# A change to a kernel

A Trainium2 kernel in raw Bass. Each change is traced through the code before it is run; then its result is given, and at the end why.

## The inputs

From the reference program:

~~~python
D_MODEL = 1024
BATCH = 1
SEQ = 256
DEPTH = 2
HEAD_DIM = 64
A_HEADS = 8
B_HEADS = 4
C_HEADS = 4
A_WIDTH = A_HEADS * HEAD_DIM
B_WIDTH = B_HEADS * HEAD_DIM
C_WIDTH = C_HEADS * HEAD_DIM
MIX_WIDTH = A_WIDTH + B_WIDTH + C_WIDTH
MOBA_BLOCK = 256
MOBA_TOPK = 3
MOBA_QCHUNK = 128
RET_CHUNK = 256
MLSTM_CHUNK = 128
PAD_MULT = 256
CONV_K = 4
RMS_EPS = 1e-6
HEAD_NORM_EPS = 1e-5
ROPE_BASE = 10000.0
SPLIT_SIZES = [A_WIDTH] * 4 + [B_WIDTH] * 4 + [C_WIDTH] * 5 + [C_HEADS, C_HEADS]
N_IN = sum(SPLIT_SIZES)
CTX_LEN = 256
GRID_W = 64
NA_HEADS = 6
NA_WIN_H = 8
NA_WIN_W = 16
NA_QBLK_W = 16
NA_KBLK_W = NA_QBLK_W + NA_WIN_W
SW_HEADS = 6
SW_KV_HEADS = 2
SW_WINDOW = 128
SW_BLOCK = 128
CONV_DIM = 256
CONV_WIDTH = 31
D_FF = 2816
EPS = 1e-6
NEG_INF = -1e30
N_BRANCH = 3
N_MOD = 9
A_DIM = NA_HEADS * HEAD_DIM
B_Q_DIM = SW_HEADS * HEAD_DIM
B_KV_DIM = SW_KV_HEADS * HEAD_DIM
IN_DIM = 3 * A_DIM + B_Q_DIM + 2 * B_KV_DIM + 2 * CONV_DIM + N_BRANCH * D_MODEL
def setup_inputs(seed=0):
    out = dict(first_inputs(seed))
    for name, value in second_inputs(seed + 1).items():
        if name != "x":
            out[name + "_2"] = value
    return out
def setup_inputs(seed=0):
    import zlib
    import numpy as np
    out = dict(_drawn_inputs(seed))
    spreads = {}
    factors = {'conv_b': 4.732,
     'ret_norm_w': 5.351,
     'mlstm_norm_w': 6.667,
     'b_gate_2': 8.0,
     'na_rpb_2': 8.0,
     'sw_sink_2': 8.0,
     'conv_dw_b_2': 6.837,
     'conv_ln_g_2': 3.577,
     'conv_ln_b_2': 8.0}
    for name, (base, spread) in spreads.items():
        noise = np.random.default_rng([zlib.crc32(name.encode()), seed]).standard_normal(out[name].shape)
        drawn = base * np.exp(spread * noise) if base else spread * noise
        out[name] = __import__('jax').numpy.asarray(drawn.astype(out[name].dtype))
    for name, factor in factors.items():
        out[name] = (out[name] * factor).astype(out[name].dtype)
    return out
~~~

## The kernel

This version passes the check below. Parts that the changes do not touch are left out, as marked.

~~~python
import concourse.bass as bass
from concourse import mybir
DEPTH = 2
D = 1024
NR = 5
NS = 3
HELD = 3
PARTS = ((0, 6), (6, 8), (14, 8))
DENSE_BANKS = (0, 1, 2)
X_, C_ = 0, 1
NORMS = ((0, X_), (1, X_), (3, C_), (2, X_), (3, X_), (4, C_), (4, X_), (5, C_), (5, X_), (6, C_), (6, X_), (7, C_),
         (7, X_), (8, X_), (9, X_))
class Unit:
    def __init__(self, src, mode, buf, stage, kb, first, last):
        self.src, self.mode, self.buf, self.stage, self.kb = src, mode, buf, stage, kb
        self.first, self.last = first, last
        self.kt = src[3]
# ... lines 18 to 21 left out
class Tile:
    def __init__(self, kind, l, i, bank, before, c0, n):
        self.kind, self.l, self.i, self.bank, self.before, self.c0, self.n = kind, l, i, bank, before, c0, n
        self.halves = range(c0 // 256, (c0 + n + 255) // 256)
        self.cols = slice(c0, c0 + n)
def mix(**steps):
    out = []
    for name, n in steps.items():
        if name == "D":
            n *= 2
        out += [((2 * i + 1) / (2 * n), name) for i in range(n)]
# ... lines 33 to 39 stand in the diff
            bank = DENSE_BANKS[turn[0] % len(DENSE_BANKS)]
            turn[0] += 1
        T.append(Tile(kind, l, i, bank, in_bank.get(bank), c0, n))
        in_bank[bank] = len(T) - 1
        return len(T) - 1
    def unit(src, mode, buf, stage, kb=0, first=True, last=True):
        U.append(Unit(src, mode, buf, stage, kb, first, last))
        return len(U) - 1
# ... lines 48 to 52 left out
    def feat(w, l, c0, nt, kind, buf, stage, n, i0=0, halves=None):
        us = [(unit((w, l, 0, 8, ((c0 + 128 * i, c0 + 128 * i + 128),)), "f", buf, stage), kind, l, i0 + i) for i in range(nt)]
        if halves:
            passes(us, halves)
        else:
            for u in us:
                passes([u], ((0, n),))
    def tokm(w, l, cols, kts, kind, buf, stage, nq, banks=None):
        ts = [tile(kind, l, q, sum(b - a for a, b in cols), banks and banks[q]) for q in range(nq)]
        k = 0
# ... lines 63 to 70 stand in the diff
    for l in range(DEPTH):
        order += ["0"] + (NORM if l else ["S", "S", "N", "H", "H"] + NORM[1:])
        feat("w_in", l, 3072, 4, "cp", "H1", l, 256)
        tokm("w_in", l, ((3584, 3840), (4352, 4360)), (3, 3, 2), "vcg", "H1", l, 2)
        order += mix(D=7)
        if l == 0:
            order += ["K"]
        feat("w_in", l, 2048, 4, "pj", "H1", l, 256, 12)
        tokm("w_in", l, ((3840, 4096), (2560, 2816)), (2, 2, 2, 2), "cobv", "H1", l, 2)
        order += mix(D=8, M=8, E=5)
        feat("w_in", l, 2816, 2, "silu", "H1", l, 256, 16)
        order += mix(D=2, M=2, T=2)
# ... lines 83 to 95 stand in the diff
    BORDER = ["("]
    BORDER += ["D", "V", "N", "D", "N", "V"]
    BORDER += ["D", "H", "N", "N", "D", "S", "N", "V"]
    BORDER += ["D", "H", "N", "N", "D", "N", "V"]
    BORDER += ["D", "N", "N", "S", "N", "H", "D", "N"]
    BORDER += ["D", "N", "N", "S", "D", "V", "N", "N"]
    BORDER += ["D", "N", "V", "D", "N", "N"]
    BORDER += ["D", "V", "N", "D"] + [")"] + ["D"] * 4
    def ffn(f, l, name, n, w, before, after):
# ... lines 105 to 123 left out
        return mix(D=nd - before - after, E=w) if w else mix(D=nd - before - after)
    def mixer(l, last, norm):
# ... lines 126 to 154 left out
        nu = 6 if last else 7
# ... lines 156 to 196 left out
        S[e].closes = True
# ... lines 198 to 206 left out
    for name in order:
        if name in "()":
            by_hand = name == "("
        elif name in "01":
# ... lines 211 to 213 left out
        else:
            if name == "N":
                if norm % 10 == 0 and not by_hand:
                    until("V", n["D"] // 2)
# ... lines 218 to 221 left out
            if name == "D" and not by_hand:
                e = n["D"] // 2
                if n["D"] % 2:
                    until("H", due[e + 1])
                    until("V", e)
                else:
# ... lines 228 to 234 stand in the diff
    def inc(self, *name):
        self.n += 1
        self.value[name] = self.n
        return self.sem, 1
    def same(self, *name):
        self.value[name] = self.n
    def at(self, *name):
        if not self.sealed:
            return self.sem, 0
        return self.sem, self.value[name]
# ... lines 245 to 247 left out
    def wait_ge(self, sem, value):
        if value > self.had.get(sem.name, 0):
            self.e.wait_ge(sem, value)
            self.had[sem.name] = value
class Counting:
    def then_inc(self, *a):
        return self
# ... lines 255 to 257 left out
    scalar_tensor_tensor = tensor_reduce = reciprocal = bn_stats = bn_aggr = memset = dma_start = op
def program(nc, t, out):
    f32 = mybir.dt.float32
    f32r = mybir.dt.float32r
# ... lines 262 to 268 stand in the diff
    RAW = sb("RAW", [128, NR, 1024])
    WH = sb("WH", [128, NS, 1024], f32r)
    WL = sb("WL", [128, NS, 1024], f32r)
    CST = sb("CST", [128, 5 * 128 + 64])
    IDN, TRI, ROT, CAU, CAT = (CST[:, 128 * i:128 * i + 128] for i in range(5))
# ... lines 274 to 278 left out
    MR = sb("MR", [128, 2, 16])
    MOD = sb("MOD", [128, DEPTH, 9, 8, 2])
# ... lines 281 to 283 left out
    def at(name, off, shape, d=f32):
        return nc.alloc_sbuf_tensor_at(name, shape, d, offset=R0 + int(off * K))
# ... lines 286 to 295 left out
    FT = at("FT", 64, [128, 2, 512])
    CB = at("CB", 106, [128, 2, 1024])
    AR = at("AR", 114, [128, 2, 1024])
    JK = at("JK", 81.5, [128, 1024], mybir.dt.bfloat16)
    PJ = at("PJ", 16, [128, 24, 256])
    VA = at("VA", 40, [128, 2, 512])
    VB = at("VB", 44, [128, 2, 256])
    VC = at("VC", 46, [128, 2, 4, 66])
    CO = at("CO", 48.25, [128, 2, 256])
# ... lines 305 to 317 stand in the diff
    YT = at("YT", 92.5, [128, 512])
    HC = at("HC", 95.5, [128, 512])
    MA = at("MA", 97.5, [128, 192])
    NU1 = at("NU1", 98.25, [128, 264])
# ... lines 322 to 324 left out
    HN = at("HN", 105.25, [128, 2, 80])
# ... lines 326 to 328 left out
    QB = at("QB", 56, [128, 4, 512])
# ... lines 330 to 333 left out
    CV = at("CV", 108.5, [128, 2, 512])
# ... lines 335 to 346 left out
    PS = [nc.alloc_psum_tensor(f"PS{i}", [128, 512], f32) for i in range(8)]
# ... lines 348 to 351 left out
    pd, ad, vd, gd = (signal(f"dense_{e}") for e in ("pe", "act", "dve", "pool"))
    pn, an, vn, gn = (signal(f"norm_{e}") for e in ("pe", "act", "dve", "pool"))
    pm, am, vm, gm = (signal(f"mlstm_{e}") for e in ("pe", "act", "dve", "pool"))
    pr, ar, vr, gr = (signal(f"ret_{e}") for e in ("pe", "act", "dve", "pool"))
    pa, aa, va = (signal(f"att1_{e}") for e in ("pe", "act", "dve"))
# ... lines 357 to 364 left out
    d_cst, d_x2, d_cs2, d_one, d_rpb, d_bm, d_cb, d_out = (
# ... lines 366 to 373 left out
    def half(x, h):
        return x[64 * (h % 2):64 * (h % 2) + 64]
    def heads(x, w):
        return x.rearrange("p (h d) -> p h d", d=w)
    def slot(j):
        return j - max(j0 for j0, _ in PARTS if j0 <= j)
    SHIFT = {3: 0, 4: 3, 5: 6, 6: 0, 7: 3, 8: 6}
    IF = MA[:, 0:16].rearrange("p (a b) -> p a b", b=8)
    F_, I_ = IF[:, :, 4:8], IF[:, :, 0:4]
    m8 = lambda i: MA[:, 16 + 8 * i:24 + 8 * i].rearrange("p (a b) -> p a b", b=4)
    LS, T1, T2, BB, RR, UU, NU_, WI, EM, DN = (m8(i) for i in range(10))
# ... lines 385 to 390 stand in the diff
        return (2, 2) if x >= 2 else (0, 4)
    def tensor_program(e):
        q = Waits(e)
        def mm(o, l, r, start=True, stop=True):
            return e.matmul(o, l, r, start=start, stop=stop)
        def released(d):
# ... lines 397 to 402 stand in the diff
            if kind in ("vcg", "cp", "cobv", "pj", "va", "qa", "v2", "qb", "ua", "ub", "gt0", "gt1", "gt2"):
                q.wait_ge(*ad.at("ev", d))
            if kind not in ("cp", "cobv", "pj", "va", "qa", "v2", "qb", "ua", "ub", "gt0", "gt1", "gt2"):
                q.wait_ge(*vd.at("ev", d))
        def operand(un, k, halves):
            l, kk = un.stage, un.kb + k
            if un.buf == "H1":
                q.wait_ge(*vn.at("h", l, kk, 0))
                return H1H[:, kk, :], H1L[:, kk, :]
            if un.buf == "H":
# ... lines 413 to 419 left out
            if un.buf == "Y1":
                if kk < 4:
                    q.wait_ge(*va.at("y", l, kk))
                elif kk < 6:
                    q.wait_ge(*vr.at("y", l, kk - 4))
# ... lines 425 to 494 left out
        def mlstm():
            P = PS[3]
            for l in range(DEPTH):
# ... lines 498 to 564 left out
                for i in range(2):
                    q.wait_ge(*vm.at("hn", l))
                    if i:
                        q.wait_ge(*vm.at("yt", l, 0))
# ... lines 569 to 573 left out
        def retention():
            PO = PS[7]
            for l in range(DEPTH):
                for i in range(4):
                    P = PS[4 + i % 2]
                    q.wait_ge(*ad.at("pj", l, 12 + i))
                    if i >= 2:
                        q.wait_ge(*vr.at("rt", l, i - 2))
                    mm(P[:, 0:256], ROT, PJ[:, 12 + i, :]).then_inc(*pr.inc("ro", l, i))
                    yield
                for h in range(5):
                    if h < 4:
                        P = PS[4 + h % 2]
                        q.wait_ge(*vr.at("ro", l, 3))
                        if h >= 2:
                            q.wait_ge(*vr.at("sc", l, h - 2))
                        kk, qq = half(PJ, h)[:, 14 + h // 2, :], half(PJ, h)[:, 12 + h // 2, :]
                        mm(P[:, 0:256], kk[:, 0:128], qq[:, 0:256])
                        mm(P[:, 256:384], kk[:, 128:256], qq[:, 128:256]).then_inc(*pr.inc("sc", l, h))
                    if h > 0:
                        g = h - 1
                        q.wait_ge(*vr.at("sc", l, g))
# ... lines 596 to 598 left out
                        S = PR[:, g % 2, :]
                        mm(PO[:, 64 * g:64 * g + 64], S[:, 0:128], vv(0))
                        mm(PO[:, 256 + 64 * g:320 + 64 * g], S[:, 128:256], vv(0), True, False)
                        mm(PO[:, 256 + 64 * g:320 + 64 * g], S[:, 256:384], vv(1), False, True).then_inc(
# ... lines 603 to 606 left out
                for i in range(2):
                    P = PS[4 + i]
                    q.wait_ge(*vr.at("hn", l))
                    for x in range(2):
                        c = 256 * x + 128 * i
                        y = e.transpose(P[:, 128 * x:128 * x + 128], YT[:, c:c + 128], IDN)
# ... lines 613 to 664 stand in the diff
                jobs = jobs2(l)
                n = len(jobs)
                for br in range(2):
                    for i in range(n + 2):
                        if i < n:
                            p, x = jobs[i]
                            if i or br:
                                q.wait_ge(*ab.at("exp", l, *((br, i - 1, 1) if i else (0, n - 1, 1))))
# ... lines 673 to 682 left out
                            k0, kt = keys2(x)
# ... lines 684 to 688 left out
                        if 0 <= j < n:
                            for a in range(2):
                                q.wait_ge(*vb.at("n", l, br, j, a))
                                if j or br:
                                    q.wait_ge(*ab.at("pt", l, *((br, j - 1, a) if j else (0, n - 1, a))))
# ... lines 694 to 698 left out
                        if 0 <= j < n and jobs[j][1] % 2:
                            p, x = jobs[j]
                            k0, kt = keys2(x)
# ... lines 702 to 705 left out
                            for y in range(kt):
                                q.wait_ge(*ad.at("v2", l, k0 + y))
# ... lines 708 to 746 left out
        return dict(D=dense(), N=norm(), M=mlstm(), T=retention(), A=attention1(), B=attention2(), P=rope(), L=lnorm())
    def scalar_program(e):
        q = Waits(e)
        def af(o, i, f, scale=1.0, bias=0.0, acc=None):
            if acc is None:
                return e.activation(o, i, f, bias=bias, scale=scale)
            return e.activation(o, i, f, bias=bias, scale=scale, accum_out=acc)
# ... lines 754 to 771 left out
        def evictions():
            silu = [0]
            for e_ in S:
                un = U[e_.u]
                for d in e_.tiles if un.last else ():
# ... lines 777 to 838 left out
                    elif x.kind in ("gt0", "gt1", "gt2"):
# ... lines 840 to 844 left out
                        af(MG[:, i % 4, 0:n], P[:, 0:n], ACT.Tanh, scale=0.5,
                           bias=ST2[:, 216 + 8 * br + i:217 + 8 * br + i]).then_inc(*ad.inc("ev", d))
# ... lines 847 to 857 left out
        def norm():
            for j, s in NORMS:
# ... lines 860 to 874 left out
                for k in range(8):
# ... lines 876 to 881 left out
                    else:
                        q.wait_ge(*vw.at("mod", (j - 3) // 3, SHIFT[j]))
                        af(H[:, k, c], NT[:, k % 2, c], ACT.Identity,
                           bias=MOD[:, (j - 3) // 3, SHIFT[j], k, s:s + 1]).then_inc(*an.inc("h", j, k, s))
                    yield
        def mlstm():
            for l in range(DEPTH):
# ... lines 889 to 899 left out
                for c in range(2):
# ... lines 901 to 903 left out
                    q.wait_ge(*vm.at("nu", l, c))
                    if c:
                        q.wait_ge(*pm.at("tp", l, 0))
                    for h in range(4):
                        i = af(MI[:, 1, 128 * h:128 * h + 128], MJ[:, 0, 128 * h:128 * h + 128], ACT.Exp,
                               bias=NU_[:, c, h:h + 1])
                    i.then_inc(*am.inc("w", l, c))
                    q.wait_ge(*vm.at("mt", l, c))
                    af(EM[:, c, :], DN[:, c, :], ACT.Exp, scale=-1.0).then_inc(*am.inc("em", l, c))
                    if c:
                        q.wait_ge(*vm.at("wi0", l))
                        af(WI[:, c, :], WI[:, c, :], ACT.Exp).then_inc(*am.inc("wi", l))
# ... lines 916 to 918 left out
                    af(MI[:, 0, :], PS[3][:, :], ACT.Copy).then_inc(*am.inc("pt", l, c))
                    yield
                    yield
                    if c == 0:
                        q.wait_ge(*vm.at("ws0", l))
                        af(WS, WS, ACT.Exp).then_inc(*am.inc("ws", l))
# ... lines 925 to 931 left out
                for i in range(2):
                    q.wait_ge(*vm.at("yt", l, i))
                    af(YH1[:, 6 + i, :], TM1[:, i, 256:512], ACT.Copy).then_inc(*am.inc("yh", l, i))
                    yield
        def retention():
            for l in range(DEPTH):
                for _ in range(15):
                    yield
                for i in range(2):
                    q.wait_ge(*vr.at("yt", l, i))
# ... lines 942 to 971 stand in the diff
                jobs = jobs2(l)
                n = len(jobs)
                for br in range(2):
                    for i in range(n + 2):
                        j = i - 1
                        if 0 <= j < n:
                            x = jobs[j][1]
                            kt = keys2(x)[1]
                            c = slice(128 * (x % 2), 128 * (x % 2) + 128)
                            for a in range(2):
# ... lines 982 to 984 left out
                                af(PT2[:, a, 0:kt, c], heads(PS[6 + a][:, 0:128 * kt], 128), ACT.Copy).then_inc(
                                    *ab.inc("pt", l, br, j, a))
                        if i < n:
                            p, x = jobs[i]
                            nk = 128 * keys2(x)[1]
                            for a in range(2):
# ... lines 991 to 994 left out
                                af(P2[:, 2 * (i % 2) + a, 0:nk], PS[4 + a][:, 0:nk], ACT.Exp, bias=ST2[:, g:g + 1],
                                   acc=ST2[:, 64 + g:65 + g]).then_inc(*ab.inc("exp", l, br, i, a))
                                if br:
                                    y = 192 + 2 * i + a
                                    af(ST2[:, y:y + 1], vec("sink", 6 * l + p + 3 * a), ACT.Exp, bias=ST2[:, g:g + 1]).then_inc(
                                        *ab.inc("sink", l, i, a))
                        j = i - 2
                        if 0 <= j < n and jobs[j][1] % 2:
# ... lines 1003 to 1005 left out
                            af(YH2[:, 3 * br + p, c], PS[3][:, 0:256], ACT.Copy).then_inc(*ab.inc("yh", l, br, j))
                        yield
        def lnorm():
            for l in range(DEPTH):
                nt = 2 if l == DEPTH - 1 else 4
                for x in range(nt):
                    yield
                    yield
                    for i in range(2):
                        V = LT[:, 1, 256 + 128 * i:384 + 128 * i]
# ... lines 1016 to 1028 left out
    def vector_program(e):
        q = Waits(e)
        def tt(o, a, b, op):
            return e.tensor_tensor(out=o, in0=a, in1=b, op=op)
        def ts(o, a, s1, s2, op0, op1):
            if op1 is None:
                return e.tensor_scalar(o, a, s1, None, op0)
            return e.tensor_scalar(o, a, s1, s2, op0, op1)
        def stt(o, a, s, b, op0, op1, acc=None):
            if acc is None:
                return e.scalar_tensor_tensor(out=o, in0=a, scalar=s, in1=b, op0=op0, op1=op1)
            return e.scalar_tensor_tensor(out=o, in0=a, scalar=s, in1=b, op0=op0, op1=op1, accum_out=acc)
        def rmax(o, i, neg):
            return e.tensor_reduce(o, i, AX.X, ALU.max, negate=neg)
# ... lines 1043 to 1055 left out
        def evictions():
            silu = [0]
            for e_ in S:
                un = U[e_.u]
                for d in e_.tiles if un.last else ():
# ... lines 1061 to 1084 left out
                    elif x.kind == "ga":
                        f, F = un.stage - 3, FT[:, i % 2, x.cols]
# ... lines 1087 to 1090 left out
                    elif x.kind == "gb":
                        f, F = un.stage - 3, FT[:, i % 2, x.cols]
# ... lines 1093 to 1116 left out
                    elif x.kind == "ub":
                        V = UT[:, 2, 0:n]
# ... lines 1119 to 1194 left out
        def head_norm(x, sig, l, src, dst, ready):
            S, A, V, R = HN[:, x, 0:48], HN[:, x, 48:64], HN[:, x, 64:72], HN[:, x, 72:80]
# ... lines 1197 to 1217 left out
        def mlstm():
            P = PS[3]
            for l in range(DEPTH):
                for i in range(4):
                    A = PJ[:, 20 + i, :]
# ... lines 1223 to 1334 left out
                for i in range(2):
                    V = TM1[:, i, 256:512]
                    q.wait_ge(*pm.at("y", l, i))
                    q.wait_ge(*vd.at("pj", l, 18 + i))
                    q.wait_ge(*vm.at("nw", l))
                    stt(V, PJ[:, 18 + i, :], SM[:, 34 + i:35 + i], P[:, 0:256], ALU.mult, ALU.mult).then_inc(*vm.inc("yt", l, i))
                    q.wait_ge(*am.at("yh", l, i))
                    tt(YL1[:, 6 + i, :], V, YH1[:, 6 + i, :].bitcast(f32), ALU.subtract).then_inc(*vm.inc("y", l, i))
                    yield
        def retention():
            PO = PS[7]
            for l in range(DEPTH):
                q.wait_ge(d_one, 48)
                ts(SM[:, 32:34], vec("ret_norm_w", 2 * l, 2), 0.5, None, ALU.mult, None).then_inc(*vr.inc("nw", l))
                for i in range(4):
                    P, A = PS[4 + i % 2], PJ[:, 12 + i, :]
                    q.wait_ge(*pr.at("ro", l, i))
                    if i:
                        q.wait_ge(*vr.at("ro", l, i - 1))
                    tt(RT[:, :], P[:, 0:256], CS1[:, 1, :], ALU.mult).then_inc(*vr.inc("rt", l, i))
                    tt(A, A, CS1[:, 0, :], ALU.mult).then_inc(*vr.inc("rc", l, i))
                    q.wait_ge(*vr.at("rc", l, i))
                    tt(A, A, RT[:, :], ALU.add).then_inc(*vr.inc("ro", l, i))
                    yield
                for h in range(5):
                    if h < 4:
# ... lines 1361 to 1363 left out
                        tt(PR[:, h % 2, :], PS[4 + h % 2][:, 0:384], DT[:, h, :], ALU.mult).then_inc(*vr.inc("sc", l, h))
# ... lines 1365 to 1368 left out
                for i in range(2):
                    q.wait_ge(*pr.at("y", l, i))
                    q.wait_ge(*vd.at("pj", l, 16 + i))
                    q.wait_ge(*vr.at("nw", l))
                    if i:
                        q.wait_ge(*vr.at("y", l, 0))
                    stt(RT[:, :], PJ[:, 16 + i, :], SM[:, 32 + i:33 + i], PS[4 + i][:, 0:256], ALU.mult, ALU.mult).then_inc(
                        *vr.inc("yt", l, i))
                    q.wait_ge(*ar.at("yh", l, i))
# ... lines 1378 to 1420 stand in the diff
                jobs = jobs2(l)
                n = len(jobs)
                for br in range(2):
                    for i in range(n + 2):
                        j = i - 1
                        if 0 <= j < n:
                            g = 2 * (n * br + j)
                            Z, Y = ST2[:, 64 + g:66 + g], ST2[:, 128 + g:130 + g]
                            if br:
                                q.wait_ge(*ab.at("sink", l, j, 1))
                                tt(Z, Z, ST2[:, 192 + 2 * j:194 + 2 * j], ALU.add).then_inc(*vb.inc("z", l, j))
                                q.wait_ge(*vb.at("z", l, j))
                            else:
                                q.wait_ge(*ab.at("exp", l, br, j, 1))
                            e.reciprocal(Y, Z).then_inc(*vb.inc("r", l, br, j))
                            q.wait_ge(*vb.at("r", l, br, j))
                            nk = 128 * keys2(jobs[j][1])[1]
                            for a in range(2):
                                P = P2[:, 2 * (j % 2) + a, 0:nk]
                                ts(P, P, Y[:, a:a + 1], None, ALU.mult, None).then_inc(*vb.inc("n", l, br, j, a))
                        if i < n:
                            p, x = jobs[i]
                            nk = 128 * keys2(x)[1]
                            q.wait_ge(*pb.at("s", l, br, i))
                            for a in range(2):
                                P = PS[4 + a]
                                if x < 2 and br == 0:
                                    q.wait_ge(*vk.at("bm", l))
                                    tt(P[:, 0:256], P[:, 0:256], BM[:, x, 2 * p + a, :], ALU.add).then_inc(*vb.inc("b", l, br, i, a))
                                elif x < 2:
                                    c = slice(128, 256) if x == 0 else slice(0, 128)
                                    tt(P[:, c], P[:, c], CAU if x == 0 else CAT, ALU.add).then_inc(*vb.inc("b", l, br, i, a))
                            for a in range(2):
                                P, g = PS[4 + a], 2 * (n * br + i) + a
                                M = ST2[:, g:g + 1]
                                if x < 2:
                                    q.wait_ge(*vb.at("b", l, br, i, a))
                                rmax(M, P[:, 0:nk], True).then_inc(*vb.inc("m" if br == 0 else "m0", l, br, i, a))
                            for a in range(2 if br else 0):
                                g, h = 2 * (n * br + i) + a, p + 3 * a
                                M = ST2[:, g:g + 1]
                                q.wait_ge(*vb.at("m0", l, br, i, a))
                                ts(M, M, SM[:, 56 + h:57 + h], None, ALU.min, None).then_inc(*vb.inc("m", l, br, i, a))
# ... lines 1464 to 1471 left out
        def rope():
            for l in range(DEPTH):
                q.wait_ge(d_cs2, 16)
                for i in range(4):
                    A, V = QB[:, i, 0:256], RT2[:, :]
# ... lines 1477 to 1484 left out
        def conv():
            for l in range(DEPTH):
                n = 256 if l == DEPTH - 1 else 512
                for j in range(31):
                    for i in range(2):
                        A = CV[:, i, 0:n].rearrange("p (s n) -> p s n", n=256)
# ... lines 1491 to 1537 left out
        def ada():
            for l in range(DEPTH):
# ... lines 1540 to 1542 left out
                for i in range(9):
                    both = l == 0 or i < 5
                    M = MR[:, i % 2, :]
                    for k in range(8):
# ... lines 1547 to 1552 left out
                        A = AR[:, y % 2, :]
# ... lines 1554 to 1590 left out
        return dict(S=splits(), N=norm(), M=mlstm(), T=retention(), A=attention1(), B=attention2(), P=rope(), C=conv(),
                    L=lnorm(), E=ada(), K=misc(), V=evictions())
    def pool_program(e):
        q = Waits(e)
        def tt(o, a, b, op):
            return e.tensor_tensor(out=o, in0=a, in1=b, op=op)
# ... lines 1597 to 1636 left out
        def mlstm():
            for l in range(DEPTH):
# ... lines 1639 to 1641 left out
                tt(HN[:, 1, 72:80], HN[:, 1, 64:72], MHALF[:, 0:8], ALU.pow).then_inc(*gm.inc("pow", l))
                for _ in range(5):
                    yield
        def retention():
            for l in range(DEPTH):
                for _ in range(12):
                    yield
                q.wait_ge(*vr.at("var", l))
                tt(HN[:, 0, 72:80], HN[:, 0, 64:72], MHALF[:, 0:8], ALU.pow).then_inc(*gr.inc("pow", l))
                for _ in range(5):
                    yield
        def lnorm():
            for l in range(DEPTH):
                for x in range(2 if l == DEPTH - 1 else 4):
                    q.wait_ge(*vl.at("var", l, x))
                    tt(SM[:, 24:25], SM[:, 16:17], MHALF[:, 0:1], ALU.pow).then_inc(*gl.inc("pow", l, x))
# ... lines 1658 to 1660 left out
        def ada():
# ... lines 1662 to 1668 left out
            for l in range(DEPTH):
# ... lines 1670 to 1674 left out
                load(72 * l)
                for x in range(72):
                    if x < 71:
                        load(72 * l + x + 1)
# ... lines 1679 to 1685 stand in the diff
                e.dma_start(scr[l, :, :], bass.AP(tensor=t["rpb"].tensor, offset=2790 * l, ap=[[0, 64], [1, 2790]])).then_inc(
                    d_rpb, 16)
            yield
            for l in range(DEPTH):
                q.wait_ge(d_rpb, 32)
# ... lines 1691 to 1746 left out
def constants():
# ... lines 1748 to 1765 left out
    alibi = np.where(k <= q, -(q - k).astype(f), f(-1e32)).astype(f)
    lg = np.log(f(1.0) - np.exp2(f(-5.0) - np.arange(4, dtype=f))).astype(f)
    dec = np.zeros((128, 4, 384), f)
    for h in range(4):
        d = (np.arange(256)[None, :] - i[:, None]).astype(f)
        full = np.where(d >= 0, np.exp((lg[h] * np.maximum(d, f(0.0))).astype(f)), f(0.0)).astype(f) * f(0.125)
        dec[:, h, 0:256] = full
        dec[:, h, 256:384] = full[:, 0:128]
    pos = np.arange(256, dtype=f)
    th = (f(1.0) / (f(10000.0) ** np.linspace(0.0, 1.0, 32, dtype=f))).astype(f)
    ang = (pos[:, None] * th[None, :]).astype(f).T
    cs1 = np.stack([np.tile(np.cos(ang), (4, 1)), np.tile(np.sin(ang), (4, 1))], axis=1).astype(f)
    inv = (f(10000.0) ** (-np.arange(16, dtype=f) / f(16))).astype(f)
# ... lines 1779 to 1784 stand in the diff
    import concourse.bacc as _bacc
    from concourse import mybir as _mybir
    from concourse.bass_utils import run_bass_kernel_spmd as _run
    nc = _bacc.Bacc("TRN2", target_bir_lowering=False, num_devices=1)
    a = {n: _np.asarray(v) for n, v in inputs.items()}
# ... lines 1790 to 1804 left out
    for u, un in enumerate(units):
        name, l, k0, kt, cols = un.src
# ... lines 1807 to 1822 left out
~~~

## The check

Each version is built for the chip and then run in the instruction-level simulator with its race detector on. The run must end, and the outputs must be finite and agree with the reference within bounds. A version can fail by a data race, a semaphore race, a deadlock, NaN or inf, wrong values, a read of memory that it has not written, or a refusal by the build. The simulator fills memory that was never written with NaN and refuses most reads of bytes that still belong to an earlier tile.

## Change 1, to the kernel above

~~~diff
--- before.py
+++ after.py
@@ -33,7 +33,7 @@
     return [name for _, name in sorted(out, key=lambda x: x[0])]
 def plan():
     U, S, T, order = [], [], [], []
-    in_bank, ropes = {}, {}
+    in_bank, ropes, att = {}, {}, {}
     turn = [0]
     def tile(kind, l, i, n, bank=None, c0=0):
         if bank is None:
@@ -63,8 +63,8 @@
         for kt in kts:
             S.append(Step(unit((w, l, k, kt, cols), "t", buf, stage, k, k == 0, k + kt == 8), 0, nq, ts))
             k += kt
-    def pairs(w, l, k0, kt, kind, buf, stage, kb, n):
-        for i in range(0, 8, 2):
+    def pairs(w, l, k0, kt, kind, buf, stage, kb, n, i0=0, nu=4):
+        for i in range(i0, i0 + 2 * nu, 2):
             S.append(Step(unit((w, l, k0, kt, ((128 * i, 128 * i + 256),)), "f", buf, stage, kb), 0, n,
                           [tile(kind, l, i, n), tile(kind, l, i + 1, n)]))
     NORM = ["N"] * 10
@@ -83,13 +83,22 @@
         feat("w_in", l, 0, 8, "pj", "H1", l, 256, 0)
         tokm("w_in", l, ((1024, 1536),), (2, 2, 2, 2), "va", "H1", l, 2)
         order += mix(D=12, M=14, T=15, E=6)
-        feat("w_in", l, 1536, 4, "silu", "H1", l, 256, 8)
-        order += mix(D=4, A=6, M=4)
+        def heads(i, n):
+            for j in range(i, i + n):
+                if j >= 2:
+                    att[l, j - 2] = T[tile("att", l, j - 2, 256)]
+            return ["A"] * n
+        feat("w_in", l, 1536, 2, "silu", "H1", l, 256, 8)
+        order += mix(D=2, M=2) + heads(0, 1)
+        feat("w_in", l, 1792, 2, "silu", "H1", l, 256, 10)
+        order += mix(D=2, M=2) + heads(1, 1)
         feat("w_in", l, 4096, 2, "silu", "H1", l, 256, 18)
-        order += mix(D=2, A=3, M=2) + ["F", "M", "M"]
-        pairs("w_out", l, 4, 4, "o1", "Y1", l, 4, 256)
-        order += mix(D=4, A=6, E=2)
-        order += mix(A=5)
+        order += mix(D=2, M=2) + ["M", "M"] + heads(2, 1)
+        pairs("w_out", l, 4, 4, "o1", "Y1", l, 4, 256, 0, 2)
+        order += mix(D=1, E=1) + heads(3, 1) + mix(D=1)
+        order += heads(4, 1)
+        pairs("w_out", l, 4, 4, "o1", "Y1", l, 4, 256, 4, 2)
+        order += mix(D=2, E=1) + heads(5, 1)
         pairs("w_out", l, 0, 4, "o0", "Y1", l, 0, 256)
         order += mix(D=4, N=10) if l else mix(D=4)
     order += NORM
@@ -228,7 +237,7 @@
                     until("S", due[e])
                     until("V", e - lag)
     order = out + ["V"] * (len(S) - n["V"])
-    return U, S, T, order, ropes
+    return U, S, T, order, ropes, att
 class Signal:
     def __init__(self, nc, name):
         self.sem, self.n, self.value, self.sealed = nc.alloc_semaphore("s_" + name), 0, {}, False
@@ -262,7 +271,7 @@
     ALU = mybir.AluOpType
     ACT = mybir.ActivationFunctionType
     AX = mybir.AxisListType
-    U, S, T, order, ROPE = plan()
+    U, S, T, order, ROPE, ATT = plan()
     NU = len(U)
     sb = lambda n, s, d=f32: nc.alloc_sbuf_tensor(n, s, d)
     X = sb("X", [128, 8, 512])
@@ -305,13 +314,12 @@
     YH1 = at("YH1", 50.25, [128, 8, 256], f32r)
     YL1 = at("YL1", 58.25, [128, 8, 256], f32r)
     DT = at("DT", 66.25, [128, 4, 384])
-    ALI = at("ALI", 72.25, [128, 2, 256])
+    ALI = at("ALI", 72.25, [128, 384])
     CS1 = at("CS1", 74.25, [128, 2, 256])
     CP = at("CP", 76.25, [128, 4, 260])
     ST1 = at("ST1", 80.5, [128, 256])
-    P1 = at("P1", 92.5, [128, 2, 256])
-    PT1 = at("PT1", 83.5, [128, 2, 256])
-    O1 = at("O1", 85.5, [128, 2, 2, 128])
+    P1 = at("P1", 92.5, [128, 2, 384])
+    PT1 = at("PT1", 83.5, [128, 2, 384])
     TM1 = at("TM1", 87.5, [128, 2, 512])
     RT = at("RT", 91.5, [128, 256])
     PR = at("PR", 92.5, [128, 2, 384])
@@ -385,6 +393,7 @@
     BL, MS, WS, MX, RHO = (m8(10 + i)[:, 0, :] for i in range(5))
     NUM = NU1[:, 0:260].rearrange("p (h d) -> p h d", d=65)
     SC0, KT, STT = MI, MK[:, 0:256], MK
+    ROWS1 = (slice(0, 128), slice(128, 384))
     def jobs2(l):
         return [(p, x) for p in range(3) for x in range(2 if l == DEPTH - 1 else 4)]
     def keys2(x):
@@ -397,6 +406,9 @@
             if d is None:
                 return
             kind = T[d].kind
+            if kind == "att":
+                q.wait_ge(*va.at("yt", T[d].l, T[d].i))
+                return
             if kind == "rope":
                 q.wait_ge(*vp.at("rt", T[d].l, T[d].i))
                 return
@@ -613,52 +625,42 @@
                     y.then_inc(*pr.inc("y", l, i))
                     yield
         def attention1():
-            LAG, NB = 2, 2
-            for l in range(DEPTH):
-                jobs = [(h, x) for h in range(8) for x in range(2)]
-                for i in range(16 + 2 * LAG):
-                    if i < 16:
-                        h, x = jobs[i]
-                        nk = 128 * (x + 1)
-                        P = PS[4 + 3 * (i % 2)][:, 0:nk]
-                        if i < 2:
+            for l in range(DEPTH):
+                for i in range(6):
+                    j = i - 2
+                    if j >= 0:
+                        d = ATT[l, j]
+                        released(d.before)
+                        P = PS[d.bank]
+                        for y in range(2):
+                            q.wait_ge(*ad.at("va", l, y))
+                            for a in range(2):
+                                q.wait_ge(*aa.at("pt", l, j, a))
+                                c = 128 * j + 64 * a
+                                z = mm(P[64 * a:64 * a + 64, 128 * y:256], VA[:, y, c:c + 64],
+                                       PT1[:, a, 0:256] if y == 0 else PT1[:, a, 256:384], y == 0, y == 1)
+                        z.then_inc(*pa.inc("v", l, j))
+                    if i < 4:
+                        if i:
+                            q.wait_ge(*aa.at("exp", l, i - 1, 1, 1))
+                        else:
                             q.wait_ge(*vr.at("yt", l, 1))
-                        else:
-                            q.wait_ge(*aa.at("exp", l, i - 2))
-                        q.wait_ge(*ad.at("pj", l, h // 2))
-                        q.wait_ge(*ad.at("pj", l, 4 + h // 2))
-                        mm(P, half(PJ, h)[:, h // 2, 128 * x:128 * x + 128], half(PJ, h)[:, 4 + h // 2, 0:nk]).then_inc(
-                            *pa.inc("s", l, i))
-                    j = i - LAG
-                    if 0 <= j < 16:
-                        P = PS[5]
-                        q.wait_ge(*aa.at("exp", l, j))
-                        if j:
-                            q.wait_ge(*aa.at("pt", l, j - 1))
-                        for x in range(jobs[j][1] + 1):
-                            y = e.transpose(P[:, 128 * x:128 * x + 128], P1[:, j % NB, 128 * x:128 * x + 128], IDN)
-                        y.then_inc(*pa.inc("t", l, j))
-                    j = i - 2 * LAG
-                    if 0 <= j < 16:
-                        h = jobs[j][0]
-                        P = PS[6][:, 64 * (j % 4):64 * (j % 4) + 64]
-                        q.wait_ge(*aa.at("pt", l, j))
-                        if j and j % 4 == 0:
-                            q.wait_ge(*va.at("yt", l, j // 4 - 1))
-                        elif j:
-                            q.wait_ge(*va.at("o", l, j - 1))
-                        kt = jobs[j][1] + 1
-                        for x in range(kt):
-                            q.wait_ge(*ad.at("va", l, x))
-                            y = mm(P, PT1[:, j % NB, 128 * x:128 * x + 128], VA[:, x, 64 * h:64 * h + 64], x == 0, x == kt - 1)
-                        y.then_inc(*pa.inc("v", l, j))
-                        if j % 4 == 3:
-                            y = j // 4
-                            P = PS[6][:, 256:512]
-                            q.wait_ge(*va.at("o", l, j))
-                            for x in range(2):
-                                i_ = e.transpose(P[:, 128 * x:128 * x + 128], O1[:, y % 2, x, :], IDN)
-                            i_.then_inc(*pa.inc("y", l, y))
+                        q.wait_ge(*ad.at("pj", l, i))
+                        q.wait_ge(*ad.at("pj", l, 4 + i))
+                        for x in range(2):
+                            for a in range(2):
+                                z = mm(PS[4 + 3 * a][:, ROWS1[x]], half(PJ, a)[:, i, 128 * x:128 * x + 128],
+                                       half(PJ, a)[:, 4 + i, 0:128 * (x + 1)])
+                        z.then_inc(*pa.inc("s", l, i))
+                    j = i - 1
+                    if 0 <= j < 4:
+                        for a in range(2):
+                            q.wait_ge(*va.at("n", l, j, a))
+                            if j:
+                                q.wait_ge(*aa.at("pt", l, j - 1, a))
+                            for y in range(3):
+                                z = e.transpose(PS[5 + a][:, 128 * y:128 * y + 128], P1[:, a, 128 * y:128 * y + 128], IDN)
+                            z.then_inc(*pa.inc("t", l, j, a))
                     yield
         def attention2():
             for l in range(DEPTH):
@@ -942,30 +944,28 @@
                     af(YH1[:, 4 + i, :], RT[:, :], ACT.Copy).then_inc(*ar.inc("yh", l, i))
                     yield
         def attention1():
-            LAG, NB = 2, 2
-            for l in range(DEPTH):
-                for i in range(16 + 2 * LAG):
-                    if i < 16:
-                        nk = 128 * (i % 2 + 1)
-                        P = PS[4 + 3 * (i % 2)][:, 0:nk]
-                        q.wait_ge(*va.at("m", l, i))
-                        if i >= NB:
-                            q.wait_ge(*pa.at("t", l, i - NB))
-                        af(P1[:, i % NB, 0:nk], P, ACT.Exp, bias=ST1[:, i:i + 1], acc=ST1[:, 64 + i:65 + i]).then_inc(
-                            *aa.inc("exp", l, i))
-                    j = i - LAG
-                    if 0 <= j < 16:
-                        nk = 128 * (j % 2 + 1)
-                        q.wait_ge(*pa.at("t", l, j))
-                        if j >= NB:
-                            q.wait_ge(*pa.at("v", l, j - NB))
-                        af(PT1[:, j % NB, 0:nk], PS[5][:, 0:nk], ACT.Copy).then_inc(
-                            *aa.inc("pt", l, j))
-                    j = i - 2 * LAG
-                    if 0 <= j < 16 and j % 4 == 3:
-                        y = j // 4
-                        q.wait_ge(*va.at("yt", l, y))
-                        af(YH1[:, y, :], RT[:, :], ACT.Copy).then_inc(*aa.inc("yh", l, y))
+            for l in range(DEPTH):
+                for i in range(6):
+                    j = i - 2
+                    if j >= 0:
+                        q.wait_ge(*va.at("yt", l, j))
+                        af(YH1[:, j, :], RT[:, :], ACT.Copy).then_inc(*aa.inc("yh", l, j))
+                    j = i - 1
+                    if 0 <= j < 4:
+                        for a in range(2):
+                            q.wait_ge(*pa.at("t", l, j, a))
+                            if j:
+                                q.wait_ge(*pa.at("v", l, j - 1))
+                            af(PT1[:, a, :], PS[5 + a][:, 0:384], ACT.Copy).then_inc(*aa.inc("pt", l, j, a))
+                    if i < 4:
+                        for a in range(2):
+                            for x in range(2):
+                                g = 4 * i + 2 * a + x
+                                q.wait_ge(*va.at("m", l, i, a, x))
+                                if i:
+                                    q.wait_ge(*pa.at("t", l, i - 1, a))
+                                af(P1[:, a, ROWS1[x]], PS[4 + 3 * a][:, ROWS1[x]], ACT.Exp, bias=ST1[:, g:g + 1],
+                                   acc=ST1[:, 64 + g:65 + g]).then_inc(*aa.inc("exp", l, i, a, x))
                     yield
         def attention2():
             for l in range(DEPTH):
@@ -1378,43 +1378,42 @@
                     tt(YL1[:, 4 + i, :], RT[:, :], YH1[:, 4 + i, :].bitcast(f32), ALU.subtract).then_inc(*vr.inc("y", l, i))
                     yield
         def attention1():
-            LAG = 2
-            for l in range(DEPTH):
-                jobs = [(h, x) for h in range(8) for x in range(2)]
-                for i in range(16 + 2 * LAG):
-                    if i < 16:
-                        h, x = jobs[i]
-                        nk = 128 * (x + 1)
-                        P = PS[4 + 3 * (i % 2)][:, 0:nk]
+            for l in range(DEPTH):
+                for i in range(6):
+                    j = i - 1
+                    if 0 <= j < 4:
+                        Z, Y = ST1[:, 64 + 4 * j:68 + 4 * j], ST1[:, 128 + 4 * j:132 + 4 * j]
+                        q.wait_ge(*aa.at("exp", l, j, 1, 1))
+                        e.reciprocal(Y, Z).then_inc(*va.inc("r", l, j))
+                        q.wait_ge(*va.at("r", l, j))
+                        for a in range(2):
+                            for x in range(2):
+                                P = P1[:, a, ROWS1[x]]
+                                z = ts(P, P, Y[:, 2 * a + x:2 * a + x + 1], None, ALU.mult, None)
+                            z.then_inc(*va.inc("n", l, j, a))
+                    o = i - 2
+                    if o >= 0:
+                        q.wait_ge(*pa.at("v", l, o))
+                        q.wait_ge(*vd.at("pj", l, 8 + o))
+                        if o:
+                            q.wait_ge(*va.at("y", l, o - 1))
+                        else:
+                            q.wait_ge(*vr.at("y", l, 1))
+                        stt(RT[:, :], PJ[:, 8 + o, :], 0.5, PS[ATT[l, o].bank][:, 0:256], ALU.mult, ALU.mult).then_inc(
+                            *va.inc("yt", l, o))
+                    if i < 4:
                         q.wait_ge(*pa.at("s", l, i))
-                        stt(P, ALI[:, x, 0:nk], 2.0 ** -(h + 1), P, ALU.mult, ALU.add).then_inc(*va.inc("b", l, i))
-                        q.wait_ge(*va.at("b", l, i))
-                        rmax(ST1[:, i:i + 1], P, True).then_inc(*va.inc("m", l, i))
-                    j = i - LAG
-                    if 0 <= j < 16:
-                        q.wait_ge(*aa.at("exp", l, j))
-                        e.reciprocal(ST1[:, 128 + j:129 + j], ST1[:, 64 + j:65 + j]).then_inc(*va.inc("r", l, j))
-                    j = i - 2 * LAG
-                    if 0 <= j < 16:
-                        h, x = jobs[j]
-                        y = j // 4
-                        q.wait_ge(*pa.at("v", l, j))
-                        q.wait_ge(*va.at("r", l, j))
-                        if y >= 2:
-                            q.wait_ge(*pa.at("y", l, y - 2))
-                        ts(O1[:, y % 2, x, 64 * (h % 2):64 * (h % 2) + 64], PS[6][:, 64 * (j % 4):64 * (j % 4) + 64],
-                           ST1[:, 128 + j:129 + j], None, ALU.mult, None).then_inc(*va.inc("o", l, j))
-                        if j % 4 == 3:
-                            q.wait_ge(*pa.at("y", l, y))
-                            q.wait_ge(*vd.at("pj", l, 8 + y))
-                            if y:
-                                q.wait_ge(*va.at("y", l, y - 1))
-                            else:
-                                q.wait_ge(*vr.at("y", l, 1))
-                            stt(RT[:, :], PJ[:, 8 + y, :], 0.5, PS[6][:, 256:512], ALU.mult, ALU.mult).then_inc(
-                                *va.inc("yt", l, y))
-                            q.wait_ge(*aa.at("yh", l, y))
-                            tt(YL1[:, y, :], RT[:, :], YH1[:, y, :].bitcast(f32), ALU.subtract).then_inc(*va.inc("y", l, y))
+                        for a in range(2):
+                            P = PS[4 + 3 * a][:, 0:384]
+                            stt(P, ALI[:, :], 2.0 ** -(2 * i + a + 1), P, ALU.mult, ALU.add).then_inc(*va.inc("b", l, i, a))
+                        for a in range(2):
+                            q.wait_ge(*va.at("b", l, i, a))
+                            for x in range(2):
+                                g = 4 * i + 2 * a + x
+                                rmax(ST1[:, g:g + 1], PS[4 + 3 * a][:, ROWS1[x]], True).then_inc(*va.inc("m", l, i, a, x))
+                    if o >= 0:
+                        q.wait_ge(*aa.at("yh", l, o))
+                        tt(YL1[:, o, :], RT[:, :], YH1[:, o, :].bitcast(f32), ALU.subtract).then_inc(*va.inc("y", l, o))
                     yield
         def attention2():
             for l in range(DEPTH):
@@ -1679,7 +1678,7 @@
                     yield
         def misc():
             for o, i in ((CS1, "cs1"), (DT, "decay"), (ALI, "alibi")):
-                e.dma_start(o[:, :, :], t[i]).then_inc(d_one, 16)
+                e.dma_start(o[...], t[i]).then_inc(d_one, 16)
             e.dma_start(CS2[:, :, :], t["cs2"]).then_inc(d_cs2, 16)
             e.dma_start(X[:, :, 256:512], t["ctxT"].rearrange("(k p) n -> p k n", p=128)).then_inc(d_x2, 16)
             for l in range(DEPTH):
@@ -1779,6 +1778,7 @@
     tk = np.arange(256)
     a2 = np.concatenate([(tk // 64).astype(f)[:, None] * inv, (tk % 64).astype(f)[:, None] * inv], axis=1).astype(f).T
     cs2 = np.stack([np.tile(np.cos(a2), (4, 1)), np.tile(np.sin(a2), (4, 1))], axis=1).astype(f)
+    alibi = np.concatenate([alibi[:, 0, 0:128], alibi[:, 1, :]], axis=1)
     return {"cst": cst, "alibi": alibi, "decay": dec, "cs1": cs1, "cs2": cs2}
 def kernel(**inputs):
     import numpy as _np
~~~

### Trace

1. Hunks in order.
- `plan`: new dict `att`; `pairs` gains `i0`, `nu`.
- Order: `silu` feat split 2+2; `heads` creates four "att" tiles per layer on `DENSE_BANKS` and emits six "A"; `"F"` removed; `o1` split into 2+2 units.
- `ATT` returned. `ALI` [128,384]; `P1`, `PT1` [128,2,384]; `O1` removed; `ROWS1`.
- `released`: kind "att" waits `va yt`.
- Tensor, scalar and vector `attention1` rewritten: scores in PS4/PS7, transposes in PS5/PS6, PV in a dense bank.
- `misc`: `o[...]`. `constants`: alibi repacked to 128+256 columns.

2. Counts. Each of the three generators yields 6 times per layer; `heads` gives 1+1+1+1+1+1 = 6. M after the D=12 mix: old 4+2+2 = 8, new 2+2+2+2 = 8. D: old 4+2+4 = 10, new 2+2+2+1+1+2 = 10. E: 2 and 2. Columns 1536..1792 (i0=8) and 1792..2048 (i0=10) cover the old four tiles. `o1` i = 0,2 then 4,6. The handling of `"F"` is in lines left out. The counts agree.

3. Space. `ALI` 1.5 KiB from 72.25 ends at 73.75, below `CS1` 74.25. `PT1` 3 KiB from 83.5 ends at 86.5, over the removed `O1`, below `TM1` 87.5. `P1` 92.5 to 95.5 equals `PR` exactly and stops at `HC` 95.5. `YT` (92.5 to 94.5) and `PR` are last read by retention matmuls and transposes. Exp at i=0 waits `va m`, which follows `pa s`, which waits `vr yt l 1`, which waits `pr y l 1`. The alias is closed by that chain.

4. Bank rotation, dense tile numbers t mod 3. `T` order: silu8 (b), silu9 (b+1), silu10 (b+2), silu11 (b), silu18 (b+1), silu19 (b+2), att0 (b), o1 0..3 (b+1, b+2, b, b+1), att1 (b+2), att2 (b), o1 4..7 (b+1, b+2, b, b+1), att3 (b+2), o0 0 (b). `before`: att0←silu11, o1[2]←att0, att1←o1[1], att2←o1[2], o1[5]←att1, o1[6]←att2, att3←o1[5], o0[1]←att3. Executed order: D(o1 0,1), A3 (att1), D(o1 2,3), A4 (att2), D(o1 4,5), D(o1 6,7), A5 (att3). att1 was created after o1[2,3] but runs before them; its predecessor o1[1] has already run, and o1[2] needs only att0's `yt` from A2. No tile waits on one that runs later on TensorE. Whether the "V" evictions of o1[1], o1[2], o1[5] are placed before the A steps on VectorE is decided by `until` and `lag`, in lines left out. The printed `until("V", e)` at an odd `n["D"]` is the only visible placement.

5. Scores. For a=0,1 the row tiles (partitions 0-63, 64-127) write PS4 and PS7, separate banks, so the Trainium skill's rule in "PSUM — Partial Sum Buffer" against two row tiles in one bank is kept. x=0 writes columns 0:128, x=1 writes 128:384, each `start=True`; the second clear touches bits only and nothing accumulates. Overwrite guard: `aa exp (i-1,1,1)` is the last of four exps on one counting semaphore; the exps follow `va m`. For i=0 `vr yt l 1` covers PS4, PS5, PS7 of retention. One increment on the last matmul is sound since matmuls complete in order.

6. VectorE versus ScalarE in one score bank. VectorE issues `rmax` in order (a0,x0), (a0,x1), (a1,x0), (a1,x1), each incrementing `va m`. ScalarE: `q.wait_ge(*va.at("m", l, i, a, x))` then `af(P1[:, a, ROWS1[x]], PS[4 + 3 * a][:, ROWS1[x]], ACT.Exp, ...)`. Run i=0, l=0. Say `b(0,0)`=v+1, `b(0,1)`=v+2, `m(0,0,0)`=v+3, `m(0,0,1)`=v+4. The exp for a=0, x=0 waits only for v+3 and reads PS4[:, 0:128]. At that moment VectorE starts `rmax(ST1[:, 1:2], PS4[:, 128:384])`, which is v+4. Is anything else in front of the exp? For i=0 the `pa t` wait is skipped, and j=-2, j=-1 issue nothing. For i=1, `pa t (l,0,a)` depends on `va n`, which is earlier in the VectorE stream than `m(1,0,1)`. So the ScalarE read of PS4 and the VectorE read of PS4 are unordered, all 128 partitions, same bank. The same holds for a=1 in PS7. The Trainium skill, "PSUM — Partial Sum Buffer", states that a ScalarE read with a VectorE read on one bank and quadrant collides even at disjoint columns. In the old code each job had one `rmax` per bank and the two banks alternated, so the exp never shared a bank with a live `rmax`. The unchanged `attention2` also has one `rmax` per bank `PS[4 + a]`. This pairing is new, and no line closes it.

7. Normalisation. `reciprocal` waits `exp (j,1,1)`, covering four accumulators `ST1[64+4j..]`; `ts` waits `r`. Index `2a+x` matches `g = 4i+2a+x`; g ≤ 15. The two `ts` per a touch disjoint columns. Exp i overwrites `P1[:, a]` after `pa t (i-1,a)`, which follows `va n`. Sound.

8. Transposes. PS5 for a=0, PS6 for a=1, fp32, 384 columns ≤ 512. Reuse waits `aa pt (j-1,a)`; the copy waits `pa t (j,a)`. For j=0 of layer 1, `va n` comes later than layer 0's `pt` through `pa s` in TensorE order after `pa v`, which waited on `pt`. Blocks: y=0 (q0,k0), y=1 (q1,k0), y=2 (q1,k1). The copy into `PT1` waits `pa v (j-1)`, emitted in the same step earlier on TensorE. No cycle appears.

9. PV. y=0: `start` into P[64a:64a+64, 0:256] with k0 against `PT1[:, a, 0:256]`; y=1 accumulates columns 128:256 with k1. a=0 and a=1 are quadrants 0-1 and 2-3, so a=1's clear leaves a=0's bits set. Column tiles may share a bank. V columns 128j+64a = 64h. Scale 2^-(2i+a+1) = 2^-(h+1). The result is feature-major [128,256], matching `PJ[:, 8+o]`. Values hold.

10. `RT` chain at step i=2: VectorE `n(1)`, `yt(0)`, then waits `s(2)`, then `yh(0)`. ScalarE `yh(0)` waits `yt(0)`, `pt(1)` waits `t(1)`, exp(2) waits `m`. TensorE `v(0)`, `s(2)` waits exp(1), `t(1)` waits `n(1)`. Each wait points backward. `yt(o)` waits `y(o-1)`, which waited `yh(o-1)`. One SBUF tensor plus one PSUM input is legal.

11. `o[...]` and the declared shape of `t["alibi"]`: the declaration is in lines left out, and the Trainium skill does not say how an ellipsis index is handled. The repack gives 128+256 = 384 columns, matching `ALI`.

12. Weighing. Counts, space, values and printed waits close. A deadlock through eviction placement or a refusal of `o[...]` rests on unseen lines. The fault of step 6 is in printed lines, lacks ordering on every schedule, and arises at the first attention step of layer 0. The forecast is a PSUM bank conflict between the x=0 exp on ScalarE and the x=1 `rmax` on VectorE in PS4.

Verdict before the run: it fails with a data race (chance of passing: 27 in 100).

### Result

The version failed with a data race.

~~~text
PsumBankConflict: PSUM bank conflict (core 0): Activation READ(PS4) and the earlier DVE READ(PS4) both use PSUM bank 4, partitions 0-31, and nothing orders them: the earlier instruction is DVE instruction #227 and engine Activation is only synchronized with DVE instructions through #226.
Prior Instruction I-4507 : DVE TensorReduce out=[dt.float32@ST1_74_set+1:[[256, 128], [1, 1]]] in=[dt.float32@PS4_set+128:[[512, 128], [1, 256]]] op=AluOpType.max axis=AxisListType.X negate=True  update:S[s_att1_dve]++1
Current Instruction I-1290 : ACT Activation wait:S[s_att1_dve]>=3 out=[dt.float32@P1_75_set:[[768, 128], [1, 128]], dt.float32@ST1_74_set+64:[[256, 128], [1, 1]]] in=[dt.float32@PS4_set:[[512, 128], [1, 128]], dt.float32@ST1_74_set:[[256, 128], [1, 1]], 1, 0] func=ActivationFunctionType.Exp  update:S[s_att1_act]++1
~~~

## Trying a fix

Step 6 found this. DVE instruction #227 is `rmax` on PS4 from column 128, `m` for a=0, x=1; Activation's `s_att1_dve>=3` covers only x=0, DVE #226. The repair orders both exps of a bank after its second maximum, `a, 1`, in PS4 and PS7 alike.

~~~diff
--- before.py
+++ after.py
@@ -962,5 +962,5 @@
                             for x in range(2):
                                 g = 4 * i + 2 * a + x
-                                q.wait_ge(*va.at("m", l, i, a, x))
+                                q.wait_ge(*va.at("m", l, i, a, 1))
                                 if i:
                                     q.wait_ge(*pa.at("t", l, i - 1, a))
~~~

Both exps of a bank now start after its last VectorE read, and the next writer of that bank waits for `exp` 1, 1. The two maxima on VectorE need no exp of the same step, so the stronger wait closes no cycle, and it changes no count and no space. The remaining risk is a second fault in eviction placement around the `att` tiles or in the layer change on PS6, both resting on lines left out. Chance of passing: 77 in 100.

The patched version passed the check.

The patched version passed, not run on a chip. The run confirms the cure for PS4. The message did not name PS7; the patched line serves both banks, and no run tested that half alone. The patch gives up the overlap of the x=0 exp with the x=1 maximum, which was the conflict, and keeps the rest. The forecast's risk in left-out lines did not show.

## Why change 1 failed

The rule that decides the case is in the Trainium skill, "PSUM — Partial Sum Buffer": two engines on one bank and quadrant at once collide, read against read and at disjoint columns included. The old code had one `rmax` per job in `PS[4 + 3 * (i % 2)]`, and the exp waited for it.

On a chip (not run), that page gives a `PSUM_COLLISION` error and mostly wrong reads when the accesses overlap.

The trace in hindsight. Step 6 decided it. Step 4 has two false entries. First, with att3 in bank b+2 and o0[0] in bank b, o0[1] takes b+1 and follows o1[7], and the tile that follows att3 is o0[2]. Second, `until("V", e)` is not the only visible placement: the diff's context prints `until("V", e - lag)` in the other branch of the D step, and the kernel prints `until("V", n["D"] // 2)` before some norm steps. Neither slip touches the fault.

Step 4 (placement of the evictions), step 2 (handling of `"F"`) and step 11 (`o[...]`, the shape of `t["alibi"]`) rested on left-out lines. The patched version built and passed, which settles those doubts for the build and the simulator.

To carry over. When a change packs several column ranges into one PSUM bank, check that every two accesses by different engines to one bank and quadrant are ordered one way or the other, reads against reads and disjoint columns included. A wait that covers only an access's own columns does not order it against the other engine's work on the rest of the bank.
